# A change to a kernel

A Trainium2 kernel in Tile. Each change is traced through the code before it is run; then its result is given, and at the end why.

## The inputs

From the reference program:

~~~python
D_MODEL = 1024
BATCH = 1
SEQ = 512
DEPTH = 2
GLA_HEADS = 4
GLA_DK = 64
GLA_DV = 128
GLA_RANK = 16
GLA_TAU = 16.0
GLA_CHUNK = 64
DIFF_HEADS = 4
DIFF_DH = 64
DIFF_DV = 2 * DIFF_DH
Q_BLOCK = 128
REL_BUCKETS = 32
REL_MAX_DIST = 128
N_GROUPS = 4
EXPERTS_PER_GROUP = 8
N_EXPERTS = N_GROUPS * EXPERTS_PER_GROUP
TOP_K = 2
D_EXPERT = D_MODEL // 2
RMS_EPS = 1e-6
GLA_QK_W = GLA_HEADS * GLA_DK
GLA_V_W = GLA_HEADS * GLA_DV
DIFF_QK_W = DIFF_HEADS * 2 * DIFF_DH
DIFF_V_W = DIFF_HEADS * DIFF_DV
IN_SPLITS = (GLA_QK_W, GLA_QK_W, GLA_V_W, GLA_V_W, GLA_RANK, GLA_RANK,
             DIFF_QK_W, DIFF_QK_W, DIFF_V_W, D_MODEL, D_MODEL)
D_IN = GLA_QK_W * 2 + GLA_V_W * 2 + GLA_RANK * 2 + DIFF_QK_W * 2 + DIFF_V_W + D_MODEL * 2
kernel_name = 'hybrid_gla_diffattn_hmoe_encoder'
_drawn_inputs = setup_inputs
def setup_inputs(seed: int = 0) -> dict:
    key = jax.random.key(seed)
    ks = jax.random.split(key, 26)
    nrm = lambda k, shape, s: jax.random.normal(k, shape, jnp.float32) * s
    gain = lambda k, shape: 1.0 + 0.05 * jax.random.normal(k, shape, jnp.float32)
    D = D_MODEL
    return {
        'x': nrm(ks[0], (BATCH, SEQ, D), 1.0),
        'c': nrm(ks[1], (BATCH, D), 1.0),
        'w_ada': nrm(ks[2], (DEPTH, D, 6 * D), 0.5 * D ** -0.5),
        'b_ada': nrm(ks[3], (DEPTH, 6 * D), 0.01),
        'norm1_g': gain(ks[4], (DEPTH, D)),
        'norm2_g': gain(ks[5], (DEPTH, D)),
        'w_in': nrm(ks[6], (DEPTH, D, D_IN), D ** -0.5),
        'gla_w_up': nrm(ks[7], (DEPTH, 2, GLA_RANK, GLA_QK_W), GLA_RANK ** -0.5),
        'gla_b_up': nrm(ks[8], (DEPTH, 2, GLA_QK_W), 0.1),
        'gla_norm_g': gain(ks[9], (DEPTH, GLA_DV)),
        'diff_qnorm_g': gain(ks[10], (DEPTH, DIFF_DH)),
        'diff_knorm_g': gain(ks[11], (DEPTH, DIFF_DH)),
        'diff_lambda': nrm(ks[12], (DEPTH, 4, DIFF_DH), 0.1),
        'diff_subnorm_g': gain(ks[13], (DEPTH, DIFF_DV)),
        'rel_bias': nrm(ks[14], (REL_BUCKETS, DIFF_HEADS), 0.5),
        'w_branch_a': nrm(ks[15], (DEPTH, GLA_V_W, D), GLA_V_W ** -0.5),
        'w_branch_b': nrm(ks[16], (DEPTH, DIFF_V_W, D), DIFF_V_W ** -0.5),
        'w_out': nrm(ks[17], (DEPTH, D, D), D ** -0.5),
        'w_router_group': nrm(ks[18], (DEPTH, D, N_GROUPS), D ** -0.5),
        'b_router_group': nrm(ks[19], (DEPTH, N_GROUPS), 0.01),
        'w_router_expert': nrm(ks[20], (DEPTH, D, N_EXPERTS), D ** -0.5),
        'b_router_expert': nrm(ks[21], (DEPTH, N_EXPERTS), 0.01),
        'w_expert_in': nrm(ks[22], (DEPTH, N_EXPERTS, D, 2 * D_EXPERT), D ** -0.5),
        'w_expert_out': nrm(ks[23], (DEPTH, N_EXPERTS, D_EXPERT, D), D_EXPERT ** -0.5),
    }
def setup_inputs(seed=0):
    import zlib
    import numpy as np
    out = dict(_drawn_inputs(seed))
    spreads = {}
    factors = {'b_ada': 3.212,
     'gla_b_up': 5.709,
     'gla_norm_g': 4.387,
     'diff_qnorm_g': 8.0,
     'diff_knorm_g': 8.0,
     'diff_lambda': 5.984,
     'diff_subnorm_g': 4.096,
     'rel_bias': 2.711,
     'b_router_group': 8.0,
     'b_router_expert': 6.913}
    for name, (base, spread) in spreads.items():
        noise = np.random.default_rng([zlib.crc32(name.encode()), seed]).standard_normal(out[name].shape)
        drawn = base * np.exp(spread * noise) if base else spread * noise
        out[name] = __import__('jax').numpy.asarray(drawn.astype(out[name].dtype))
    for name, factor in factors.items():
        out[name] = (out[name] * factor).astype(out[name].dtype)
    return out
~~~

## The kernel

This version passes the check below. Parts that the changes do not touch are left out, as marked.

~~~python
import math
from contextlib import ExitStack
import concourse.bass as bass
import concourse.tile as tile
from concourse import mybir
from concourse.bass import ds
F32 = mybir.dt.float32
F32R = mybir.dt.float32r
BF16 = mybir.dt.bfloat16
I32 = mybir.dt.int32
U8 = mybir.dt.uint8
AF = mybir.ActivationFunctionType
ALU = mybir.AluOpType
AX = mybir.AxisListType
PSUM = bass.MemoryType.PSUM
DRAM = bass.MemoryType.DRAM
P = 128
D = 1024
S = 512
NT = S // P
KT = D // P
H = 4
NE = 32
CAP = 64
NSP = 16
NFIX = 4
NWIDE = 2
NPL = NE + NWIDE
# ... lines 29 to 34 left out
def build(tc, x_in, c_in, w_ada, b_ada, norm1_g, norm2_g, w_in, gla_w_up, gla_b_up, gla_norm_g,
          diff_qnorm_g, diff_knorm_g, diff_lambda, diff_subnorm_g, rel_bias,
          w_branch_a, w_branch_b, w_out, w_rg, b_rg, w_re, b_re, w1, w2, out, depth=2, dbg=None):
    nc = tc.nc
    top = ExitStack()
    def pool(name, side=None, space=None, bufs=1):
# ... lines 41 to 43 left out
        if space is not None:
# ... lines 45 to 48 left out
    wp = top.enter_context(pool("wp"))
    ps_m = top.enter_context(pool("ps_m", space=PSUM))
    ps_s = top.enter_context(pool("ps_s", space=PSUM))
    dr = top.enter_context(pool("dr", space=DRAM))
# ... lines 53 to 55 left out
    def s_bank(name):
        return ps_s.tile([P, 512], F32, tag="s", name=name, bufs=4)
    def const(shape, dt, name):
        return cp.tile(shape, dt, name=name, tag=name)
    ident = const([P, P], F32, "ident")
    nc.gpsimd.memset(ident, 0.0)
    nc.gpsimd.affine_select(ident, ident, pattern=[[-1, P]], compare_op=ALU.not_equal, fill=1.0,
# ... lines 63 to 74 left out
    for k, (step, chan, op) in enumerate([(1, -1, ALU.is_ge), (-1, 1, ALU.is_ge),
                                          (-1, 1, ALU.is_gt), (1, -1, ALU.is_gt)]):
        nc.gpsimd.affine_select(tri[:, k, :], tri[:, k, :], pattern=[[step, P]], compare_op=op, fill=0.0,
# ... lines 78 to 89 left out
    before = const([P, P], BF16, "before")
# ... lines 91 to 93 left out
    nc.gpsimd.affine_select(before, before, pattern=[[1, P]], compare_op=ALU.is_gt, fill=0.0,
                            base=0, channel_multiplier=-1)
    ip_cm = pool("ip")
    ip = ip_cm.__enter__()
    def iota(shape, name, pattern, base=0, chan=0):
        ti = ip.tile([P, 512], I32, tag="iota_i", name=f"{name}_i", bufs=2)
# ... lines 100 to 109 left out
    exp_no = slot_no[:, 0:NE]
    slot_1 = slot_no[:, 1:65]
    caps = iota([8], "caps", [[CAP, 8]], base=CAP)
    unit_no = slot_no[:, 0:NSP]
    pair_no = iota([8], "pair_no", [[2, 8]])
    tie = iota([NE], "tie", [[-1, NE]], base=NE - 1)
    nc.vector.tensor_scalar(tie[:, 0:NFIX], tie[:, 0:NFIX], float(1 << 20), None, op0=ALU.add)
    place = const([P, NPL], F32, "place")
    nc.vector.tensor_copy(place[:, 0:NFIX], exp_no[:, 0:NFIX])
    pv_ = place[:, NFIX:NFIX + 4 * NWIDE].rearrange("p (g c) -> p g c", c=4)
    for c_ in range(2):
# ... lines 121 to 126 stand in the diff
        rb = bp.tile([P, H * 32], F32, tag="acc", name="rb", bufs=2)
        nc.sync.dma_start(rb, rel_bias.rearrange("(o b) h -> o (b h)", o=1).broadcast_to([P, H * 32]))
        rb = rb.rearrange("p (b h) -> p h b", h=H)
        halves = []
        for half in range(2):
            F = wp.tile([P, H, 512], F32, tag="w", name=f"F{half}", bufs=NW)
            o = 512 * half - 511
            for (lo, b), (hi, _) in zip(BUCKETS[:-1], BUCKETS[1:]):
                lo, hi = max(lo, o), min(hi, o + 512)
                if lo < hi:
                    nc.scalar.activation(F[:, :, lo - o:hi - o], rb[:, :, b:b + 1].broadcast_to([P, H, hi - lo]), AF.Copy)
            if half == 1:
                nc.gpsimd.memset(F[:, :, 511:512], 0.0)
            halves.append(F)
        return halves
    def bias_store(halves):
        for half, F in enumerate(halves):
# ... lines 144 to 151 left out
    for l_ in range(2):
        nc.sync.dma_start(rows[24 + 32 * l_:56 + 32 * l_, :], b_ada[l_:l_ + 1, 0:4 * D].rearrange("o (k p) -> (o k) p", p=P))
# ... lines 154 to 157 left out
    p_ = s_bank("vecs_p")
    nc.tensor.transpose(p_[:, 0:88], rows[0:88, :], ident[0:88, 0:88])
    nc.vector.tensor_copy(vecs, p_[:, 0:88])
# ... lines 161 to 163 left out
    ct = pp.tile([P, KT], F32, name="ct")
# ... lines 165 to 168 left out
    gb = pp.tile([P, KT], F32, name="gb")
# ... lines 170 to 175 left out
    def ada_cols(l, j, tp, name):
        t = pp.tile([P, KT], F32, tag=name, name=name, bufs=1)
        v = tp.tile([P, D], F32, tag="bias", name=f"{name}_r", bufs=2)[0:KT, 0:P]
        nc.sync.dma_start(v, rows_d[j].rearrange("o (k p) -> (o k) p", p=P))
        p = s_bank(f"{name}_p")
        nc.tensor.transpose(p[:, 0:KT], v, ident[0:KT, 0:KT])
        nc.vector.tensor_tensor(t, p[:, 0:KT], bcol[:, l, 8 * j:8 * j + 8], op=ALU.add)
        return t
    rows_d = dr.tile([6, 1, D], F32, name="rows_d")
    def ada_ahead(l, j, ap, slot):
        acc = ap.tile([P, D], F32, tag="acc", name=f"acc{l}_{j}", bufs=2)
        for q in range(4):
            w = slot(f"wada{l}_{j}{q}").rearrange("p a n -> p (a n)").rearrange("p (k n) -> p k n", k=2)
# ... lines 189 to 195 left out
        def total():
            p = s_bank(f"acc{l}_{j}_p")
            for n in range(2):
                ns = slice(n * 512, (n + 1) * 512)
                nc.tensor.matmul(p[64 * n:64 * n + 1, :], ones[:, 0:1], acc[:, ns], start=True, stop=True)
            for n in range(2):
                ns, r_ = slice(n * 512, (n + 1) * 512), slice(64 * n, 64 * n + 1)
                nc.scalar.activation(acc[r_, ns], p[r_, :], AF.Copy)
# ... lines 204 to 212 left out
    def rstd_of(ss, n, tp):
# ... lines 214 to 218 left out
        yi = tp.tile([P, w_], I32, tag="rs_y", name="rs_y", bufs=1)
# ... lines 220 to 223 left out
        nc.vector.tensor_scalar(yi, ss.bitcast(I32), 1, None, op0=ALU.logical_shift_right)
# ... lines 225 to 239 left out
    def low_part(lo, src, hi, spare=None):
        flip[0] += 1
        if flip[0] % 4 == 0 if spare is None else spare:
# ... lines 243 to 249 left out
    def project(src, act, name, sp, natural, evac, ready=(), spare=0):
        nk = src.shape[0] // P
        banks = [mm_bank(f"{name}_b{j}") for j in range(4)]
        for q in range(nk // 4):
            w = ready[q] if q < len(ready) else load_w(src[q * 512:(q + 1) * 512].rearrange("(k p) n -> p k n", p=P), f"{name}_w{q}")
            for kk in range(4):
# ... lines 256 to 258 left out
                nc.scalar.activation(whi, w[:, kk, :], AF.Copy)
                low_part(wlo, w[:, kk, :], whi, k < spare if spare else None)
                ahi, alo = act(k)
                for j in range(4):
                    js = slice(j * P, (j + 1) * P)
# ... lines 264 to 269 left out
    xs = dr.tile([NT, P, D], F32, name="xs")
    x_src = x_in.rearrange("o (t p) d -> (o t) p d", p=P)
    shift = {0: pp.tile([P, KT], F32, name="shift0")}
    gain = {0: pp.tile([P, KT], F32, name="gain0")}
    first_ada, first_w = [], []
    ss0 = ap0.tile([P, NT], F32, name="ss0")
    def load_quarter(q):
        w = ap0.tile([P, KT, 2, 256], F32, tag="w0", name=f"wada0_q{q}", bufs=4)
        for a in range(2):
            for i, j in enumerate((1, 0)):
# ... lines 280 to 282 left out
        first_ada.append(w)
# ... lines 284 to 286 left out
    for q in range(4):
        load_quarter(q)
        if q % 2 == 0:
            w = wp.tile([P, 4, 512], F32, tag="w", name=f"qk0_w{q}", bufs=NW)
            first_w.append(w)
# ... lines 292 to 295 left out
    def add_quarter(q):
        acc = ap0.tile([P, 2, 256], F32, tag="acc", name=f"acc0_q{q}", bufs=2)
        for k in range(KT):
# ... lines 299 to 314 left out
    for l in range(depth):
        lam_init = 0.8 - 0.6 * math.exp(-0.3 * l)
        slot_h = lambda dt, nm: pp.tile([P, 512], dt, tag="h", name=nm, bufs=2 * KT)
# ... lines 318 to 329 left out
        with pool(f"n1_{l}") as n1:
            def across(k):
                p = s_bank(f"xT{l}_{k}")
                for t in range(NT):
                    src = xn[t // 2][:, t % 2, :] if l == 0 else x[:, t, :]
                    ins = nc.tensor.transpose(p[:, t * P:(t + 1) * P], src[:, k * P:(k + 1) * P], ident)
# ... lines 336 to 355 left out
                    xg_[k] = n1.tile([P, S], F32, tag="xg", name=f"xg{l}_{k}", bufs=KT)
# ... lines 357 to 367 left out
            def first_qk():
# ... lines 369 to 390 left out
                V, G = nc.vector, nc.gpsimd
# ... lines 392 to 530 left out
            th = g.tile([P, 512], F32, tag="on", name=f"th{l}_{j}", bufs=2)
# ... lines 532 to 542 left out
        def out_norm(po, gain, name, wpool, oT, h, nb):
            sq = wpool.tile([P, NT, P], F32, tag="on", name=f"{name}_sq", bufs=nb)
# ... lines 545 to 549 left out
            on = wpool.tile([P, NT, P], F32, tag="on", name=f"{name}_on", bufs=nb)
# ... lines 551 to 553 left out
            pt = s_bank(f"{name}_T")
# ... lines 555 to 558 left out
        def gla_decays(h):
            n_ = f"g{l}_{h}"
# ... lines 561 to 595 left out
        def gla_chunks(h, qdT, kiT, dec):
            n_ = f"g{l}_{h}"
# ... lines 598 to 626 left out
        def gla_out(h, qdT, aT, st, so):
            n_ = f"g{l}_{h}"
# ... lines 629 to 640 left out
        now = gla_decays(0)
# ... lines 642 to 652 left out
        for h in range(H):
            next_vector()
            got = gla_chunks(h, *now)
            next_vector()
            if h + 1 < H:
                now = gla_decays(h + 1)
# ... lines 659 to 679 left out
        nc.vector.tensor_reduce(le, lp, axis=AX.X, op=ALU.add)
# ... lines 681 to 700 left out
        for h in range(H):
            n_ = f"a{l}_{h}"
# ... lines 703 to 707 left out
            for c_ in range(2):
                cs = slice(h * P + 64 * c_, h * P + 64 * c_ + 64)
                for src, nm in ((dq, "q"), (dk, "k")):
                    pt = s_bank(f"{n_}_t{nm}{c_}")
                    nd = a.tile([P, NT, 2, 64], F32, tag="on", name=f"{n_}_{nm}n{c_}", bufs=5)
                    nc.vector.tensor_tensor(
                        nd, src[:, :, cs].rearrange("p t (o d) -> p t o d", o=1).broadcast_to([P, NT, 2, 64]),
                        ss8[:, 0 if nm == "q" else 1, :, 2 * h + c_].rearrange(
                            "p (t o d) -> p t o d", o=1, d=1).broadcast_to([P, NT, 2, 64]), op=ALU.mult)
                    for t in range(NT):
                        nc.tensor.transpose(pt[:, t * P:(t + 1) * P], nd[:, t].rearrange("p o d -> p (o d)"), ident)
                    hi_ = a.tile([P, S], F32R, tag=nm + "h", name=f"{n_}_{nm}h{c_}", bufs=2)
                    if nm == "q":
                        lo_ = a.tile([P, S], F32R, tag="ql", name=f"{n_}_ql{c_}", bufs=2)
                        nc.scalar.activation(hi_, pt, AF.Copy, scale=gqk)
                        nc.vector.scalar_tensor_tensor(lo_, pt, gqk, hi_.bitcast(F32), op0=ALU.mult, op1=ALU.subtract)
                        qh.append(hi_)
                        ql.append(lo_)
                    else:
                        nc.scalar.activation(hi_, pt, AF.Copy)
                        nc.vector.tensor_tensor(hi_[64:128], pt[64:128], hi_[64:128].bitcast(F32), op=ALU.subtract)
                        kk_.append(hi_)
            po = s_bank(f"{n_}_o")
            for qt in range(NT):
                m_ = f"{n_}_{qt}"
                mx = a.tile([P, 2], F32, tag="mx", name=f"{m_}_mx", bufs=3)
                sm = a.tile([P, 2], F32, tag="sm", name=f"{m_}_sm", bufs=3)
                es = []
                for c_ in range(2):
                    pl = s_bank(f"{m_}_l{c_}")
                    qs = slice(qt * P, (qt + 1) * P)
                    nc.tensor.matmul(pl, qh[c_][:, qs], kk_[c_], start=True, stop=False)
                    nc.tensor.matmul(pl, ql[c_][:, qs], kk_[c_], start=False, stop=True)
                    e = a.tile([P, S], F32, tag="e", name=f"{m_}_e{c_}", bufs=4)
# ... lines 742 to 746 left out
                    es.append(e)
# ... lines 748 to 751 left out
                pw = s_bank(f"{m_}_w")
                for k in range(NT):
                    nc.tensor.transpose(pw[:, k * P:(k + 1) * P], es[0][:, k * P:(k + 1) * P], ident)
                wT = a.tile([P, S], F32, tag="on", name=f"{m_}_wT", bufs=5)
                nc.scalar.activation(wT, pw, AF.Copy)
# ... lines 757 to 759 left out
            for i in range(2):
                obT[i][h] = slot_o(F32R, f"obT{l}_{i}{h}")
            out_norm(po, sbg.rearrange("p (o d) -> p o d", o=1).broadcast_to([P, NT, P]), f"{n_}_n", a, obT, h, 5)
        def gate(c0, dst, slot, name):
            for n in range(2):
# ... lines 765 to 767 left out
                project(w_in[l, :, c0 + 512 * n:c0 + 512 * (n + 1)], hact, f"{name}{l}_{n}", d1, False, evac)
        ta, tb, mh, ml = [None] * KT, [None] * KT, [None] * KT, [None] * KT
        gate(3104, ta, slot_b, "ga")
        for n in range(2):
# ... lines 772 to 774 left out
            project(w_branch_a[l, :, 512 * n:512 * (n + 1)], lambda k: (oaT[0][k], oaT[1][k]),
                    f"ya{l}_{n}", d1, False, evac)
# ... lines 777 to 793 left out
        for n in range(2):
            def evac(j, bank, n=n):
# ... lines 796 to 798 left out
                mh[k] = slot_a(F32R, f"mh{l}_{k}")
                ml[k] = (slot_a if k == 0 else slot_b)(F32R, f"ml{l}_{k}")
                nc.scalar.activation(mh[k], ta[k], AF.Copy)
                low_part(ml[k], ta[k], mh[k])
            project(w_branch_b[l, :, 512 * n:512 * (n + 1)], lambda k: (obT[0][k], obT[1][k]),
                    f"yb{l}_{n}", d1, False, evac)
        wr = rw.tile([P, KT, 36], F32, name="wr")
# ... lines 806 to 813 left out
        shT = e_.tile([P, KT, 36], F32, tag="tm", name=f"shT{l}", bufs=2)
        p = s_bank(f"brs{l}_p")
        nc.vector.tensor_tensor(shT, wr, sh2c.rearrange("p (k o) -> p k o", o=1).broadcast_to([P, KT, 36]), op=ALU.mult)
        nc.vector.tensor_reduce(brs, shT.rearrange("p k n -> p n k"), axis=AX.X, op=ALU.add)
# ... lines 818 to 831 left out
        R = ea.tile([P, NT, NE], F32, name="R")
        G = ea.tile([P, NT, NE], F32, name="G")
        turn_D = [0]
        def slot_D(dt, shape, name):
            turn_D[0] += 1
            return (ea if turn_D[0] % 2 else mp).tile(shape, dt, tag="Dt", name=name, bufs=1)
        def evac_x(n):
            def evac(j, bank):
                ns = slice(512 * n, 512 * (n + 1))
                tm = e_.tile([P, 512], F32, tag="tm", name=f"tm{l}_{n}{j}", bufs=2)
# ... lines 842 to 844 left out
        project(w_out[l, :, 0:512], lambda k: (mh[k], ml[k]), f"wo{l}_0", d1, True, evac_x(0))
        lgt = rw.tile([P, NT, 36], F32, name=f"lgt{l}", tag="lgt")
        ss = rw.tile([P, NT], F32, name=f"ss2_{l}", tag="ss2")
        hT, xG, hh, hl = ({} for _ in range(4))
        for what, t, n in ((hT, 0, 0), (hT, 1, 0), (hT, 2, 0), (hT, 3, 0), (xG, 0, 0), (xG, 0, 1), (hT, 0, 1), (hT, 1, 1),
                           (xG, 1, 0), (xG, 1, 1), (hT, 2, 1), (hT, 3, 1), (xG, 2, 0), (xG, 2, 1), (xG, 3, 0), (xG, 3, 1)):
            what[t, n] = slot_h(F32, f"{'hT' if what is hT else 'xG'}{l}_{t}{n}n")
        lg0 = rw.tile([P, NT, 36], F32, name=f"lg0_{l}", tag="lg0")
        ssh = rw.tile([P, 2, NT], F32, name=f"ssh_{l}", tag="ssh")
        def scaled(t, n):
            ns = slice(512 * n, 512 * (n + 1))
            nc.scalar.activation(hT[t, n], x[:, t, ns], AF.Square, accum_out=ssh[:, n, t:t + 1])
            nc.vector.tensor_tensor(xG[t, n], x[:, t, ns], G2[:, ns], op=ALU.mult)
        def turned(t, n):
            pt = s_bank(f"hT{l}_{t}{n}p")
            for k in range(4):
                ins = nc.tensor.transpose(pt[:, k * P:(k + 1) * P], xG[t, n][:, k * P:(k + 1) * P], ident)
                if n:
                    tc.keep_in_program_order(ins)
            nc.scalar.activation(hT[t, n], pt, AF.Copy)
        def route(pr, t, n):
            for k in range(4):
                ins = nc.tensor.matmul(pr, hT[t, n][:, k * P:(k + 1) * P], wr[:, 4 * n + k, :], start=(k == 0), stop=(k == 3))
                if n:
                    tc.keep_in_program_order(ins)
# ... lines 870 to 872 left out
        def logits(t):
            pr = s_bank(f"router{l}_{t}")[:, 0:36]
            route(pr, t, 1)
            nc.vector.tensor_tensor(lgt[:, t, :], pr, lg0[:, t, :], op=ALU.add)
            nc.vector.scalar_tensor_tensor(lgt[:, t, :], lgt[:, t, :], ss[:, t:t + 1], brs, op0=ALU.mult, op1=ALU.add)
        def normed(t):
            for n in range(2):
                ns = slice(512 * n, 512 * (n + 1))
                if t < 2:
                    hn = xG[t, n]
                    nc.vector.scalar_tensor_tensor(hn, xG[t, n], ss[:, t:t + 1], sh2[:, ns], op0=ALU.mult, op1=ALU.add)
                else:
# ... lines 885 to 890 stand in the diff
                nc.gpsimd.tensor_tensor(hl[t, n], hn, hh[t, n].bitcast(F32), op=ALU.subtract)
        tt = nc.vector.tensor_tensor
        rmax = lambda o, i: nc.vector.tensor_reduce(o, i, axis=AX.X, op=ALU.max)
        rsum = lambda o, i: nc.vector.tensor_reduce(o, i, axis=AX.X, op=ALU.add)
        bc3 = lambda ap, n: ap.rearrange("p (t o) -> p t o", o=1).broadcast_to([P, ap.shape[1], n])
        row3 = lambda ap, nt, n: ap.rearrange("p (o n) -> p o n", o=1).broadcast_to([P, nt, n])
        in_groups = lambda ap: ap.rearrange("p t (g e) -> p t g e", g=4)
        def both(a, b):
# ... lines 899 to 901 left out
        def assign(a, b, make, before_it):
            nt = b - a
            vt = lambda nm, n, dt=F32: make(nt * n, nm, dt).rearrange("p (t n) -> p t n", t=nt)
            def first_max(dst, val, top, n, tmp, nm):
                tt(tmp, val, bc3(top, n), op=ALU.is_equal)
                tt(tmp, tmp, row3(down8[:, 8 - n:8], nt, n), op=ALU.mult)
                mx_ = make(nt, nm)
# ... lines 909 to 915 left out
            es_, ev = in_groups(vt(f"es_{a}", 32)), vt(f"ev{a}", 8)
            tt(es_, in_groups(lgt[:, a:b, 4:36]), both(ohg, ev)[0], op=ALU.mult)
            rsum(ev, es_.rearrange("p t g e -> p t e g"))
# ... lines 919 to 927 left out
            Mh = vt(f"Mh{a}", NE, BF16)
# ... lines 929 to 931 left out
        def counts(d):
            a, Mhs = d["a"], d["Mh"]
            d["bank"] = bank = s_bank(f"rank{l}_{a}")
            for t in range(a, a + 2):
                o_ = bank[:, (t - a) * NE:(t - a + 1) * NE]
# ... lines 937 to 939 left out
        def ranks(d, R_):
            nc.vector.scalar_tensor_tensor(R_, d["bank"][:, 0:2 * NE].rearrange("p (t e) -> p t e", t=2), 1.0, d["all"],
                                           op0=ALU.add, op1=ALU.mult)
        def gates(d, G_):
            a, make, ohg, t8 = d["a"], d["make"], d["ohg"], d["t8"]
            ge = d["t4"]
            tt(ge, d["gl"], bc3(d["gm"], 4), op=ALU.subtract)
            nc.scalar.activation(ge, ge, AF.Exp)
            pg = make(2, f"pg{a}")
            rsum(pg, ge)
            nc.vector.reciprocal(pg, pg)
            ex = d["mk"]
            tt(ex, d["ev"], bc3(d["m1"], 8), op=ALU.subtract)
            nc.scalar.activation(ex, ex, AF.Exp)
            se, p2 = make(2, f"se{a}"), make(2, f"p2{a}")
            rsum(se, ex)
            nc.vector.reciprocal(se, se)
            tt(p2, d["m2"], d["m1"], op=ALU.subtract)
            nc.scalar.activation(p2, p2, AF.Exp)
            tt(p2, p2, se, op=ALU.mult)
            den = make(2, f"den{a}")
            tt(den, se, p2, op=ALU.add)
            nc.vector.reciprocal(den, den)
            tt(den, den, pg, op=ALU.mult)
            tt(se, se, den, op=ALU.mult)
            tt(p2, p2, den, op=ALU.mult)
            gk = d["e2"]
            tt(gk, d["oh1"], bc3(se, 8), op=ALU.mult)
            tt(t8, d["oh2"], bc3(p2, 8), op=ALU.mult)
            tt(gk, gk, t8, op=ALU.add)
            tt(in_groups(G_), *both(ohg, gk), op=ALU.mult)
        def one_hot(D_, R_, n):
            return nc.vector.tensor_tensor(
                D_.rearrange("p (e s) -> p e s", e=n),
                R_.rearrange("p (e o) -> p e o", o=1).broadcast_to([P, n, CAP]),
                slot_1.rearrange("p (o s) -> p o s", o=1).broadcast_to([P, n, CAP]), op=ALU.is_equal)
        def gather_into(bank, k, D_, W, ts):
            for t in ts:
                for kk in range(2):
                    n_, k_ = divmod(k + kk, 4)
                    cs = slice(k_ * P, (k_ + 1) * P)
                    o_ = bank[:, kk * W:(kk + 1) * W]
                    ins = nc.tensor.matmul(o_, hh[t, n_][:, cs], D_[t], start=(t == 0 and kk == 0), stop=False)
                    if t < 2:
                        tc.keep_in_program_order(ins)
                    nc.tensor.matmul(o_, hl[t, n_][:, cs], D_[t], start=False, stop=(t == NT - 1 and kk == 1))
# ... lines 986 to 989 left out
        for q in (1, 0):
            w = load_w(w_out[l, q * 512:(q + 1) * 512, 512:1024].rearrange("(k p) n -> p k n", p=P), f"wo{l}_1w{q}")
            for kk in range(4):
# ... lines 993 to 999 left out
                nc.scalar.activation(whi, w[:, kk, :], AF.Copy)
# ... lines 1001 to 1003 left out
        def products(j, lo, hi):
            js = slice(j * P, (j + 1) * P)
            for i in range(lo, hi):
                k = (i + 4) % KT
                three(banks[j], (mh[k][:, js], ml[k][:, js]), wo[k], i == 0, i == KT - 1)
            if hi == KT:
# ... lines 1010 to 1012 left out
        if dbg == "mix":
            for j in range(NT):
                products(j, 0, KT)
        else:
            pr0 = s_bank(f"router{l}_h")
            early = lambda t: route(pr0[:, t * 36:(t + 1) * 36], t, 0)
# ... lines 1019 to 1022 left out
            early(0)
            early(1)
# ... lines 1025 to 1027 left out
            early(2)
            early(3)
# ... lines 1030 to 1043 left out
            early = assign(0, 2, lambda n, nm, dt=F32: ea.tile([P, n], dt, name=nm), [])
            D0 = slot_D(F32R, [P, NT, 256], f"D{l}_0")
            gbank = {}
            def begin(k):
                gbank[k] = mm_bank(f"m{l}_0_g{k}")
                gather_into(gbank[k], k, [D0[:, 0, :], D0[:, 1, :]], 256, (0, 1))
# ... lines 1050 to 1054 left out
            counts(early)
            products(3, 7, 8)
            ranks(early, R[:, 0:2])
            for t in range(2):
                hot = one_hot(D0[:, t, :], R[:, t, 0:4], 4)
# ... lines 1060 to 1079 left out
        m_cm = pool(f"m_{l}")
        m = m_cm.__enter__()
        tok_no = m.tile([P, S], F32, name="tok_no")
        oh_p = m.tile([P, NPL, NE], F32, name="oh_p")
        eid = m.tile([P, NPL], I32, name="eid")
        oh_u = m.tile([P, NSP, NE], F32, name="oh_u")
        base = m.tile([P, NSP], F32, name="base")
        uid = m.tile([P, NSP], I32, name="uid")
        npair = m.tile([P, 1], I32, name="npair")
# ... lines 1089 to 1091 left out
        mp = mp_cm.__enter__()
        tok_i = mp.tile([P, S], I32, tag="Sm", name=f"tok_i{l}", bufs=2)
        nc.gpsimd.iota(tok_i, pattern=[[1, S]], base=1, channel_multiplier=0)
        nc.gpsimd.tensor_copy(tok_no, tok_i)
        late = assign(2, 4, lambda n, nm, dt=F32: r.tile([P, n], dt, name=nm), early["Mh"])
        counts(late)
        pk_ = late["bank"]
        for t in range(NT):
            nc.tensor.matmul(pk_[:, 2 * NE:3 * NE], ones_h, late["Mh"][t], start=(t == 0), stop=(t == NT - 1))
        normed(2)
        normed(3)
        ranks(late, R[:, 2:4])
        def select(oh, n, name):
            picked = []
            for src, nm in ((R, "R"), (G, "G")):
                t2 = mp.tile([P, 4, NT, NE], F32, tag="t2", name=f"{name}_t2{nm}", bufs=1)[:, 0:n]
                nc.vector.tensor_tensor(t2, src.rearrange("p (o t) e -> p o t e", o=1).broadcast_to([P, n, NT, NE]),
                                        oh.rearrange("p n (o e) -> p n o e", o=1).broadcast_to([P, n, NT, NE]), op=ALU.mult)
                d = mp.tile([P, 4, NT], F32, tag="c" + nm, name=f"{name}_c{nm}", bufs=2)[:, 0:n]
                nc.vector.tensor_reduce(d, t2, axis=AX.X, op=ALU.add)
                picked.append(d.rearrange("p n t -> p t n"))
            return picked
        def order():
# ... lines 1115 to 1121 stand in the diff
            rsum(rk, sq_)
            tt(oh_p, across(rk, NPL), along(place, NPL), op=ALU.is_equal)
            ef = r.tile([P, NPL], F32, name="ef")
            for p0, n in ((NPL - NE, NE), (0, NPL - NE)):
                tt(sq_[:, 0:n], oh_p[:, p0:p0 + n], across(exp_no, n), op=ALU.mult)
                rsum(ef[:, p0:p0 + n], sq_[:, 0:n])
            nc.vector.tensor_copy(eid, ef)
            ext, un = r.tile([P, NE], F32, name="ext"), r.tile([P, NE], F32, name="un")
            nc.vector.tensor_scalar(ext, rk, float(NFIX), float(CAP), op0=ALU.is_ge, op1=ALU.mult)
            nc.vector.tensor_scalar(un, rk, float(NFIX + NWIDE), None, op0=ALU.is_lt)
            tt(ext, ext, un, op=ALU.mult)
            tt(cnt, cnt, ext, op=ALU.subtract)
            u3 = mp.tile([P, NE, 8], F32, tag="Sm", name=f"u3_{l}", bufs=2)
            tt(u3, cnt.rearrange("p (e o) -> p e o", o=1).broadcast_to([P, NE, 8]),
               caps.rearrange("p (o k) -> p o k", o=1).broadcast_to([P, NE, 8]), op=ALU.is_gt)
            rsum(un, u3)
            ca, cb = r.tile([P, NE], F32, name="ca"), r.tile([P, NE], F32, name="cb")
            nc.vector.tensor_copy(ca, un)
            sft = 1
            while sft < NE:
                nc.vector.tensor_copy(cb[:, 0:sft], ca[:, 0:sft])
                tt(cb[:, sft:NE], ca[:, sft:NE], ca[:, 0:NE - sft], op=ALU.add)
                ca, cb = cb, ca
                sft *= 2
            ue = lambda ap: ap.rearrange("p (o e) -> p o e", o=1).broadcast_to([P, NSP, NE])
            uj = lambda ap: ap.rearrange("p (j o) -> p j o", o=1).broadcast_to([P, NSP, NE])
# ... lines 1148 to 1153 left out
            nc.vector.tensor_scalar(base, base, 1.0, float(CAP), op0=ALU.add, op1=ALU.mult)
            tt(oh_u, ue(exp_no), uj(uf), op=ALU.is_equal)
            uq = mp.tile([P, NSP, NE], F32, tag="Sm", name=f"uq_{l}", bufs=2)
# ... lines 1157 to 1160 left out
            nc.vector.tensor_scalar(uf, uf, float(NE - 1), None, op0=ALU.min)
            nc.vector.tensor_copy(uid, uf)
            u8 = r.tile([P, 8], F32, name="u8")
            nc.vector.tensor_scalar(u8, pair_no, ca[:, NE - 1:NE], None, op0=ALU.is_lt)
            nf = r.tile([P, 1], F32, name="nf")
            rsum(nf, u8)
            nc.vector.tensor_copy(npair, nf)
        def holds(Gc, n, name):
            tgs = mp.tile([P, NT, 10], F32R, tag="tgs", name=f"{name}_tgs", bufs=2)
            nc.vector.tensor_copy(tgs[:, :, 0], tok_id)
            nc.vector.tensor_copy(tgs[:, :, 1], tok_id)
# ... lines 1172 to 1194 stand in the diff
        def place_for(name):
            n = turn[0]
            turn[0] += 1
            pl, tag, nb = first_tags[n] if n < len(first_tags) else tags[(n - len(first_tags)) % len(tags)]
            return pl.tile([P, 2, D], F32, tag=tag, name=name, bufs=nb)
        def part(wd, e, rs, cs, t_):
            v = t_.rearrange("p a d -> p (a d)").rearrange("p (k n) -> p k n", n=cs.stop - cs.start)
            if isinstance(e, int):
# ... lines 1203 to 1207 left out
        def ahead(wd, e, name):
            held = {}
            def rows(k, n):
                q = k // 2
                if q not in held:
                    held[q] = part(wd, e, slice(q * 256, (q + 1) * 256), slice(0, D), place_for(f"{name}{q}"))
                return held[q][:, k % 2, 512 * n:512 * (n + 1)]
            return rows
        def by_columns(wd, e, name):
            held = {}
            def rows(k, n):
                if n not in held:
                    held[n] = part(wd, e, slice(0, 512), slice(512 * n, 512 * (n + 1)), place_for(f"{name}{n}"))
                return held[n][:, k, :]
            return rows
        def one_by_one(wd, e, buf):
            def rows(k, n):
                if n == 0:
                    nc.sync.dma_start(buf, wd[l][ds(e, 1), k * P:(k + 1) * P, :].rearrange("e p n -> p (e n)"))
# ... lines 1227 to 1240 stand in the diff
                        steps.pop(0)()
                    self.pgu = [mm_bank(f"{name}_gu{n_}") for n_ in range(2)]
                pgu = self.pgu
                for k in range(lo, hi):
                    if steps and k and k % 2 == 0:
                        steps.pop(0)()
                    ws = [[w(k, n_) for w in self.w1s] for n_ in range(2)]
                    for n_ in range(2):
                        for i, h_ in enumerate(self.hs):
                            nc.tensor.matmul(pgu[n_][h_, :], xg[:, k, d0 + h_.start:d0 + h_.stop],
# ... lines 1251 to 1265 stand in the diff
                nc.scalar.activation(self.h, pgu[0], AF.Silu)
                nc.vector.scalar_tensor_tensor(self.h, self.h, gt, pgu[1], op0=ALU.mult, op1=ALU.mult)
            def turn(self):
                ph = s_bank(f"{self.name}_hT")
                for k in range(4):
                    nc.tensor.transpose(ph[:, k * P:(k + 1) * P], self.h[:, k * P:(k + 1) * P], ident)
                self.hT = mp.tile([P, 512], F32, tag="hTe", name=f"{self.name}_hTe", bufs=2)
                nc.scalar.activation(self.hT, ph, AF.Copy)
            def result(self):
# ... lines 1275 to 1277 left out
                if self.split:
# ... lines 1279 to 1281 left out
                for n, k, i in order_:
                    h_ = self.hs[i]
                    nc.tensor.matmul(py[n][h_, :], self.hT[:, k * P + h_.start:k * P + h_.stop],
                                     self.w2s[i](k, n), start=(k == 0), stop=(k == 3))
                for n in range(2):
                    self.parted(py, n)
            def parted(self, py, n):
                ym = sh2
                if n == 0:
                    y = mp.tile([P, 2, D], F32R, tag="y", name=f"{self.name}_y", bufs=2)
                    self.yh, self.yl = y[:, 0, :], y[:, 1, :]
                ns = slice(512 * n, 512 * (n + 1))
                nc.vector.tensor_tensor(ym[:, ns], py[n], g2b[:, ns], op=ALU.mult)
                nc.scalar.activation(self.yh[:, ns], ym[:, ns], AF.Copy)
                if self.split:
                    nc.vector.tensor_tensor(self.yl[:, ns], ym[:, ns], self.yh[:, ns].bitcast(F32), op=ALU.subtract)
                else:
                    low_part(self.yl[:, ns], ym[:, ns], self.yh[:, ns])
            def add(self, t, n):
                ns = slice(512 * n, 512 * (n + 1))
                pc_ = s_bank(f"{self.name}_c{t}{n}")
                nc.tensor.matmul(pc_, self.Sm[:, t * P:(t + 1) * P], self.yh[:, ns], start=True, stop=False)
                nc.tensor.matmul(pc_, self.Sm[:, t * P:(t + 1) * P], self.yl[:, ns], start=False, stop=True)
                nc.vector.tensor_tensor(x[:, t, ns], x[:, t, ns], pc_, op=ALU.add)
            def combine(self, ts):
# ... lines 1307 to 1330 stand in the diff
            return [weights(p_, s_, [0] if big and s_ == 0 else [2 * s_, 2 * s_ + 1]) for s_ in range(n // 2)]
        def weights(p_, s_, cs):
            es_ = [p_ + c if p_ < NFIX else nc.sync.value_load(eid[0:1, p_ + c:p_ + c + 1], min_val=0, max_val=NE - 1) for c in cs]
# ... lines 1334 to 1340 stand in the diff
                with tc.For_i(0, n_more, 1) as it:
                    nm = f"m{l}_d"
                    es_ = [nc.sync.value_load(uid[0:1, ds(it * 2 + i, 1)], min_val=0, max_val=NE - 1) for i in range(2)]
                    Rc, Gc = select(oh_u[:, ds(it * 2, 2), :], 2, nm)
# ... lines 1345 to 1365 stand in the diff
                        for w in u.w2s:
                            w(k, 0)
                    us[1].hidden(0, 2)
                elif u.split:
                    u.hidden(0, 4)
                    last.combine(range(NT))
                    u.hidden(4)
# ... lines 1373 to 1392 stand in the diff
            ns = slice(512 * n, 512 * (n + 1))
            for t in range(NT):
                last.add(t, n)
                dst = xs[t] if l + 1 < depth else out[0, t * P:(t + 1) * P, :]
                nc.sync.dma_start(dst[:, ns], x[:, t, ns])
        mp_cm.__exit__(None, None, None)
        r_cm.__exit__(None, None, None)
        m_cm.__exit__(None, None, None)
# ... lines 1401 to 1415 left out
def kernel(**inputs):
# ... lines 1417 to 1421 left out
    for name in _INS:
        a = _np.ascontiguousarray(inputs[name])
        arrays[f"in_{name}_dram"] = a
        args.append(nc.dram_tensor(f"in_{name}_dram", a.shape, mybir.dt.from_np(a.dtype), kind="ExternalInput").ap())
    for i, (shape, dtype) in enumerate(_OUTS):
        args.append(nc.dram_tensor(f"out_{i}_dram", shape, mybir.dt.from_np(_np.dtype(dtype)),
# ... lines 1428 to 1432 left out
~~~

## The check

Each version is built for the chip and then run in the instruction-level simulator with its race detector on. The run must end, and the outputs must be finite and agree with the reference within bounds. A version can fail by a data race, a semaphore race, a deadlock, NaN or inf, wrong values, a read of memory that it has not written, or a refusal by the build. The simulator fills memory that was never written with NaN and refuses most reads of bytes that still belong to an earlier tile. Tile gives a tile its slot at its first write; tiles of one tag take their slots in the order in which the code first writes them, while other ready work may be reordered; a deadlock over slots is found when the kernel is built. The race detector takes semaphore waits and drains, with what follows from them, as order. Queue order serves between TensorE's matmuls and transposes, except in the row-tile case below; on another engine it does not order a compute instruction's write after an earlier compute instruction's read, whatever the distance. It also counts as data races, when nothing orders them, two engines on one PSUM bank and 32-partition quadrant, reads included; two matmuls from different row tiles of one tiling mode into one bank and quadrant; and two Pool instructions in which different Q7 cores both read or both write the same 16 partitions, the cores being counted from each operand's start partition. A wait on an engine's compute instruction covers its earlier compute instructions. Most reads of SBUF or PSUM bytes last written under another tensor's name are refused, padding included.

## Change 1, to the kernel above

~~~diff
--- before.py
+++ after.py
@@ -121,6 +121,12 @@
         nc.vector.tensor_copy(pv_[:, :, c_], exp_no[:, NFIX:NFIX + NWIDE])
     nc.vector.tensor_copy(pv_[:, :, 2:4], exp_no[:, NFIX + NWIDE:NFIX + 3 * NWIDE].rearrange("p (g c) -> p g c", c=2))
     nc.vector.tensor_copy(place[:, NFIX + 4 * NWIDE:NPL], exp_no[:, NFIX + 3 * NWIDE:NE])
+    hrow = [[dr.tile([S + 1, 512], F32, name=f"hrow{l_}_{n}") for n in range(2)] for l_ in range(2)]
+    zt = ip.tile([P, 512], I32, tag="iota_i", name="zeros", bufs=2).bitcast(F32)
+    nc.gpsimd.memset(zt, 0.0)
+    for l_ in range(2):
+        for n in range(2):
+            nc.gpsimd.dma_start(hrow[l_][n][0:1, :], zt[0:1, :])
     ip_cm.__exit__(None, None, None)
     skew = dr.tile([H, P, SPAN], F32, name="skew")
     def bias_table(bp):
@@ -885,6 +891,7 @@
                     hn = mp.tile([P, 512], F32, tag="sg", name=f"hn{l}", bufs=2) if t == NT - 1 and n else xG[t, n]
                     nc.scalar.activation(hn, xG[t, n], AF.Copy, scale=ss[:, t:t + 1])
                     nc.gpsimd.tensor_tensor(hn, hn, sh2[:, ns], op=ALU.add)
+                nc.gpsimd.dma_start(hrow[l][n][1 + t * P:1 + (t + 1) * P, :], hn)
                 hh[t, n] = slot_h(F32R, f"hh{l}_{t}{n}")
                 hl[t, n] = slot_h(F32R, f"hl{l}_{t}{n}")
                 nc.scalar.activation(hh[t, n], hn, AF.Copy)
@@ -1115,7 +1122,7 @@
             cnt, key, rk = (r.tile([P, NE], F32, name=nm) for nm in ("cnt", "key", "rk"))
             nc.vector.tensor_copy(cnt, pk_[:, 2 * NE:3 * NE])
             nc.vector.scalar_tensor_tensor(key, cnt, float(NE), tie, op0=ALU.mult, op1=ALU.add)
-            sq_ = slot_D(F32, [P, NE, NE], f"sq_{l}")
+            sq_ = mp.tile([P, NE, NE], F32, tag="Dt", name=f"sq_{l}", bufs=1)
             across = lambda ap, n: ap.rearrange("p (o e) -> p o e", o=1).broadcast_to([P, n, NE])
             along = lambda ap, n: ap.rearrange("p (e o) -> p e o", o=1).broadcast_to([P, n, NE])
             tt(sq_, across(key, NE), along(key, NE), op=ALU.is_gt)
@@ -1172,23 +1179,50 @@
             nc.vector.tensor_copy(tgs[:, :, 2:2 + n], Gc)
             nc.vector.tensor_tensor(tgs[:, :, 2 + n:2 + 2 * n], Gc, tgs[:, :, 2:2 + n].bitcast(F32), op=ALU.subtract)
             return tgs
-        def gather(Rc, n, name, steps=None):
+        def hots(Rc, n, name, ts, Dt=None):
+            Dt = Dt if Dt is not None else slot_D(F32R, [P, NT, 256], f"{name}_D")
+            for t in ts:
+                ins = one_hot(Dt[:, t, 0:n * CAP], Rc[:, t, :], n)
+            return Dt, ins
+        def gather(n, name):
             W = n * CAP
-            begun = 2 if steps is not None else 0
-            Dt = D0 if begun else slot_D(F32R, [P, NT, 256], f"{name}_D")
-            for t in range(begun, NT):
-                ins = one_hot(Dt[:, t, 0:W], Rc[:, t, :], n)
             xg = mp.tile([P, KT, 256], F32, tag="xg", name=f"{name}_x", bufs=2)
             def step(k):
-                pg_ = gbank[k] if begun else s_bank(f"{name}_g{k}")
-                gather_into(pg_, k, [Dt[:, t, 0:W] for t in range(NT)], W, range(begun, NT))
+                pg_ = gbank[k]
+                gather_into(pg_, k, [D0[:, t, 0:W] for t in range(NT)], W, range(2, NT))
                 nc.scalar.activation(xg[:, k:k + 2, 0:W], pg_[:, 0:2 * W].rearrange("p (k s) -> p k s", k=2), AF.Copy)
-            if steps is None:
-                for k in range(0, KT, 2):
-                    step(k)
-            else:
-                steps += [lambda k=k: step(k) for k in range(0, KT, 2)]
-            return Dt, xg, ins
+            return xg, [lambda k=k: step(k) for k in range(0, KT, 2)]
+        def marks(Dt, tgs, n, s_, name):
+            d0 = P * s_
+            pi = s_bank(f"{name}_i")
+            for t in range(NT):
+                nc.tensor.matmul(pi[:, 0:2 + 2 * n], Dt[:, t, d0:d0 + P], tgs[:, t, 0:2 + 2 * n], start=(t == 0), stop=(t == NT - 1))
+            tok = mp.tile([P, 1], F32, tag="tok", name=f"{name}_tok", bufs=4)
+            gt = mp.tile([P, 1], F32, tag="gt", name=f"{name}_gt", bufs=4)
+            nc.vector.tensor_copy(tok, pi[:, 0:1])
+            for i in range(2):
+                g0, h_ = 2 + 2 * s_ + i, slice(64 * i, 64 * i + 64)
+                nc.vector.tensor_reduce(gt[h_], pi[h_, g0:g0 + n + 1:n], axis=AX.X, op=ALU.add)
+            return tok, gt
+        def fetch(tok, name):
+            idx = mp.tile([P, 1], I32, tag="idx", name=f"{name}_idx", bufs=2)
+            nc.vector.tensor_copy(idx, tok)
+            rows_ = []
+            for n_ in range(2):
+                rows_.append(slot_h(F32, f"{name}_r{n_}"))
+                nc.gpsimd.indirect_dma_start(out=rows_[n_], out_offset=None, in_=hrow[l][n_],
+                                             in_offset=bass.IndirectOffsetOnAxis(ap=idx, axis=0))
+            return rows_
+        def bring(got, name):
+            xg = mp.tile([P, KT, 256], F32, tag="xg", name=f"{name}_x", bufs=2)
+            for s_, (_, _, rows_) in enumerate(got):
+                for n_ in range(2):
+                    pt = s_bank(f"{name}_xT{s_}{n_}")
+                    for k in range(4):
+                        nc.tensor.transpose(pt[:, k * P:(k + 1) * P], rows_[n_][:, k * P:(k + 1) * P], ident)
+                    nc.scalar.activation(xg[:, 4 * n_:4 * n_ + 4, s_ * P:(s_ + 1) * P],
+                                         pt.rearrange("p (k s) -> p k s", k=4), AF.Copy)
+            return xg
         turn = [0]
         tags = [(wa, "wa", NWA)] * NWA + [(wb, "wb", NWB)] * NWB + [(wp, "w", NW)] * NW
         first_tags = tags[:NWA] + tags[-NW:] + tags[NWA:NWA + NWB] + [(mp, "xg", 2), (mp, "y", 2), (mp, "y", 2)]
@@ -1227,14 +1261,13 @@
                 return buf[:, 512 * n:512 * (n + 1)]
             return rows
         class Slots:
-            def __init__(self, w1s, w2s, got, s_, name, split=False):
+            def __init__(self, w1s, w2s, s_, name, split=False):
                 self.split = split
-                self.w1s, self.w2s, self.got, self.s_, self.name = w1s, w2s, got, s_, name
+                self.w1s, self.w2s, self.s_, self.name = w1s, w2s, s_, name
                 ne = len(w1s)
                 self.hs = [slice(i * P // ne, (i + 1) * P // ne) for i in range(ne)]
             def hidden(self, lo=0, hi=KT):
-                Dt, xg, tgs, n = self.got
-                d0, name = P * self.s_, self.name
+                xg, d0, name = self.xg, P * self.s_, self.name
                 if lo == 0:
                     if steps:
                         steps.pop(0)()
@@ -1251,15 +1284,9 @@
                                              ws[n_][i], start=(k == 0), stop=(k == KT - 1))
                 if hi < KT:
                     return
-                pi = s_bank(f"{name}_i")
-                for t in range(NT):
-                    nc.tensor.matmul(pi[:, 0:2 + 2 * n], Dt[:, t, d0:d0 + P], tgs[:, t, 0:2 + 2 * n], start=(t == 0), stop=(t == NT - 1))
-                tok = mp.tile([P, 1], F32, tag="tok", name=f"{name}_tok", bufs=2)
-                gt = mp.tile([P, 1], F32, tag="gt", name=f"{name}_gt", bufs=2)
-                nc.vector.tensor_copy(tok, pi[:, 0:1])
-                for i in range(2):
-                    g0, h_ = 2 + 2 * self.s_ + i, slice(64 * i, 64 * i + 64)
-                    nc.vector.tensor_reduce(gt[h_], pi[h_, g0:g0 + n + 1:n], axis=AX.X, op=ALU.add)
+                if self.marks is None:
+                    self.marks = marks(D0, tgs0, 4, self.s_, name)
+                tok, gt = self.marks
                 self.Sm = mp.tile([P, S], F32R, tag="Sm", name=f"{name}_S", bufs=2)
                 nc.vector.tensor_scalar(self.Sm, tok_no, tok, None, op0=ALU.is_equal)
                 self.h = mp.tile([P, 512], F32, tag="sg", name=f"{name}_sg", bufs=2)
@@ -1307,24 +1334,16 @@
                 for t in ts:
                     for n in range(2):
                         self.add(t, n)
-        def group(p_):
+        def start(p_):
             nm = f"m{l}_{p_}"
             n = min(4, NPL - p_)
-            if p_ < NFIX:
-                Rc, Gc = R[:, :, 0:4], G[:, :, 0:4]
-            else:
-                Rc, Gc = select(oh_p[:, p_:p_ + n, :], n, nm)
-            big = NFIX <= p_ < NFIX + 4 * NWIDE
-            if big:
+            Rc, Gc = select(oh_p[:, p_:p_ + n, :], n, nm)
+            if NFIX <= p_ < NFIX + 4 * NWIDE:
                 nc.vector.tensor_scalar(Rc[:, :, 1], Rc[:, :, 1], float(CAP), None, op0=ALU.subtract)
-            *got, ins = gather(Rc, n, nm, steps if p_ < NFIX else None)
-            if p_ < NFIX:
-                with tc.issue_after(ins.ins):
-                    gates(early, G[:, 0:2])
-                    gates(late, G[:, 2:4])
-                    order()
-            got = (*got, holds(Gc, n, nm), n)
-            return got
+            return hots(Rc, n, nm, range(NT))[0], holds(Gc, n, nm), n, nm
+        def find(Dt, tgs, n, nm):
+            got = [marks(Dt, tgs, n, s_, f"{nm}{s_}") for s_ in range(n // 2)]
+            return [(*m_, fetch(m_[0], f"{nm}{s_}")) for s_, m_ in enumerate(got)]
         def passes(p_):
             n = min(4, NPL - p_)
             big = NFIX <= p_ < NFIX + 4 * NWIDE
@@ -1334,7 +1353,7 @@
             nm = f"m{l}_{p_}{s_}"
             return Slots([ahead(w1, e, f"{nm}_w1{i}") for i, e in enumerate(es_)],
                          [(by_columns if p_ + 2 >= NPL else ahead)(w2, e, f"{nm}_w2{i}") for i, e in enumerate(es_)],
-                         None, s_, nm, p_ + 2 >= NPL)
+                         s_, nm, p_ + 2 >= NPL)
         def rest():
             n_more = nc.values_load(npair[0:1, 0:1], min_val=0, max_val=8)
             with tc.If(n_more > 0):
@@ -1345,21 +1364,34 @@
                     for i in range(2):
                         nc.vector.tensor_scalar(Rc[:, :, i], Rc[:, :, i], base[:, ds(it * 2 + i, 1)], None, op0=ALU.subtract)
                     bufs = (G2, mp.tile([P, 2, D], F32, tag="y", name=f"{nm}_w", bufs=2)[:, 0, :])
+                    got = find(hots(Rc, 2, nm, range(NT))[0], holds(Gc, 2, nm), 2, nm)
                     u = Slots([one_by_one(w1, e, b) for e, b in zip(es_, bufs)],
-                              [one_by_one(w2, e, b) for e, b in zip(es_, bufs)], (*gather(Rc, 2, nm)[:2], holds(Gc, 2, nm), 2), 0, nm)
+                              [one_by_one(w2, e, b) for e, b in zip(es_, bufs)], 0, nm)
+                    u.xg, u.marks = bring(got, nm), got[0][:2]
                     u.hidden()
                     u.turn()
                     u.result()
                     u.combine(range(NT))
         steps = []
         groups = [0, 12, 4, 16, 20, 8, 24, 28, 32]
-        todo, us = group(groups[0]), passes(groups[0])
+        _, ins = hots(R[:, :, 0:4], 4, f"m{l}_0", range(2, NT), D0)
+        with tc.issue_after(ins.ins):
+            gates(early, G[:, 0:2])
+            gates(late, G[:, 2:4])
+            order()
+        tgs0 = holds(G[:, :, 0:4], 4, f"m{l}_0")
+        xg, steps = gather(4, f"m{l}_0")
+        us = passes(groups[0])
+        for u in us:
+            u.xg, u.marks = xg, None
         last = None
         for gi in range(len(groups)):
-            for u in us:
-                u.got = todo
             now = us
             for s_, u in enumerate(now):
+                more_ = s_ == len(now) - 1 and gi + 1 < len(groups)
+                if more_:
+                    nxt = start(groups[gi + 1])
+                mid = lambda: find(*nxt) if more_ else None
                 if gi == 0 and s_ == 0:
                     u.hidden()
                     for k in (0, 2):
@@ -1373,20 +1405,24 @@
                     u.turn()
                     last = None
                 else:
-                    u.hidden(2 if gi == 0 else 0)
+                    u.hidden(2 if gi == 0 else 0, 5)
+                    got = mid()
+                    u.hidden(5)
                 if last:
                     last.combine((0, 1))
                 if not u.split:
                     u.turn()
                 if last:
                     last.combine((2, 3))
-                if s_ == len(now) - 1 and gi + 1 < len(groups):
+                if more_:
                     us = passes(groups[gi + 1])
                     if gi == 5:
                         for w, k in [(w, k) for k in (0, 2) for w in u.w2s] + [(w, k) for k in (0, 2) for w in us[0].w1s]:
                             w(k, 0)
                         rest()
-                    todo = group(groups[gi + 1])
+                    xg = bring(got, f"m{l}_{groups[gi + 1]}")
+                    for s2, v in enumerate(us):
+                        v.xg, v.marks = xg, got[s2][:2]
                 u.result()
                 last = u
         for n in range(2):
~~~

### Trace

1. The hunks, in order.
- Four DRAM tiles `hrow[l_][n]` of [513, 512] f32; tile `zt` of tag `iota_i` (pool `ip`, bufs=2), memset on GpSimd; four GpSimd DMAs zero row 0.
- `normed`: a GpSimd DMA stores `hn` into rows `1 + t*P` to `1 + (t+1)*P` of `hrow[l][n]`.
- `order`: `sq_` fixed in `mp`, tag `Dt`, bufs=1; `turn_D` no longer advances here.
- `gather` replaced by `hots`, `gather` (group 0 only), `marks` (`tok`, `gt` bufs 2 to 4), `fetch` (`idx`, two `slot_h` tiles of tag `h`, indirect DMA), `bring` (tag `s` banks, tag `xg`).
- `Slots.__init__` drops `got`; `hidden` reads `self.xg`, `self.marks`.
- `group` becomes `start` and `find`; `weights` drops `None`.
- `rest` uses `find` and `bring` in the `For_i`.
- Main loop: `start` moves before the last pass, `find` after k=4, `bring` after `rest()`.

2. Is every row of `hrow` written before it is gathered? Row 0 comes from `zt[0:1, :]`. Rows 1 to 512 come from `normed(t)` for t = 0..3 and n = 0, 1: t=0 gives 1:129, t=3 gives 385:513, the last row of `S + 1`. The index is `pi[:, 0:1]`, the one-hot sum of `tok_id`; an empty slot gives 0, the zero row. `tok_id` is defined in omitted lines; `is_equal` against `tok_no` (iota `base=1`) fixes it at 1..512 for the combine, so the index stays within 0..512. Stores and gathers name the same Tile DRAM tile, so Tile orders them.

3. Operand legality. `indirect_dma_start` is on GpSimd, which the Trainium skill, page DMA: Bandwidth & Descriptors, gives as the engine for indirect transfers; source and destination are both f32, no cast; repeated source rows are allowed. `idx` is an I32 copy of an integer below 2^24, in SBUF. `tok` is read from PSUM by VectorE. The transposes write 4×128 fp32 columns, one bank. The copy into `xg[:, 4n:4n+4, s_*P:(s_+1)*P]` has shape [P, 4, 128] on both sides, and `hidden` reads columns `d0 = P*s_`, which match.

4. Tag `Dt`: does the changed parity block a slot? `turn_D`: `D0` is call 1 in `ea`. `sq_` sits in `mp`. `start(12)` is call 2, `mp`; its first write follows `order()`, whose last use of `sq_` is `rsum(ef...)`, all earlier. `start(4)` is call 3, `ea`, waiting on `D0`, last read by `marks` of group 0 pass 1. `start(16)` is call 4, and so on: 20→5, 8→6, 24→7 (`ea`), `rest` 8 (`mp`), 28→9, 32→10. Each `Dt` is last read in `find`, in the same pass as its `start`, so every slot is released by earlier code. Ten calls per layer keep `D0` of layer 1 on `ea`.

5. Tag `tgs`, bufs=2. At gi=0, s_=1, `start(12)` takes the second slot while `tgs0` holds the first until `hidden(5)`. `start(4)` reuses a slot whose tile is long read. At gi=5, `tgs` of group 24 is finished by `find` before `rest()`; `holds` inside the loop has room.

6. Tags `tok`, `gt`, bufs=4. Order of first writes in group 0: pass 0 (A), `find(12)` (B, C), pass 1 in `hidden(5)` (D): four, A already read. `find(4)` at gi=1, s_=1 writes E, F after k=4: A and D are read, B was read in `hidden(5)` of s_=0, C is live until `hidden(5)`. Live count C, E, F = 3. At gi=5 the two of group 24 are held across `rest()`, and the loop takes one more: 3 of 4. No shortage.

7. Tag `h`, bufs=16. `hh` and `hl` are 8 + 8 tiles; the last readers of those of t = 2, 3 are the gather steps of group 0. `steps` holds four closures (k = 0, 2, 4, 6), two popped in `hidden` at `lo == 0` and one each at k = 2 and 4 of gi=0, s_=0. All come before the first `fetch` in program order and none depends on it, so the four `rows_` tiles get slots. In the old code `rest` read `hh`; now nothing later does. Across `rest()` four row tiles are held and two more are taken: 6 of 16.

8. Tag `xg`, bufs=2, per layer. The weight tile of `first_tags` index NWA+NW+NWB takes a slot as before. Group 0's `xg` is first written in `step(0)`. `bring` stands where `group` stood, after `passes` and `rest()`, so the number and order of `xg` tiles are those of the old `gather`. At gi=5, `xg` of group 8 is last read by `hidden(5)` before the `If`; `xg` of group 24 is made after it; the loop's own `xg` finds a slot. Whether the `xg`-tag weight tile is released in time depends on NWA, NW, NWB, which are left out; its position among the `place_for` calls is untouched by the diff, since `passes` and the `w(k, n)` order are kept.

9. Tag `s`, bufs=4. `late["bank"]` is live until `order()` copies `cnt`. `pi` is now taken in the middle of `hidden`, whose accumulators come from `mm_bank`, a different pool; each `pi` is read at once by VectorE only. The `pg_` banks of tag `s` and their ScalarE readers go, and `pt` in `bring` is read by ScalarE only. Up to four `pt` per `bring` take banks of tag `s`, with TensorE writes in program order. The indirect DMAs feeding them depend on `marks`, on the stores to `hrow` and on slots of tag `h` freed by earlier code; no cycle forms. The accumulation in `pgu` split as k = 0..4 and 5..7 keeps `start=(k == 0)`, and `pi` lives in another bank, so its `start` clears no bits of `pgu`.

10. Loop by hand. gi=0, s_=0: `more_` false, `hidden()` computes `marks(D0, tgs0, 4, 0)`, and `us[1].hidden(0, 2)` has `xg` set. gi=0, s_=1: `hidden(2, 5)`, `find`, `hidden(5)` with `marks` None for `D0`. Middle passes with s_=0 set `got = None`, after the previous `got` was consumed by `bring`. gi=7, s_=1: `start(32)` has n = min(4, 34−32) = 2, one pass, `got[0]`. gi=8: `split` is true (32+2 ≥ 34), `more_` false, `marks` already set. In `marks`, `g0:g0+n+1:n` selects the high and low gate columns as before.

11. Name checks on reads. `hn` is `xG[t, n]` or the `sg` tile, read under its own name; the added DMA read only delays release of those slots, and the `hh`, `hl` tiles written next wait on it. For t=3, n=1 `hn` is in tag `sg`, so the slot scarcity of tag `h` is as before. `zt` is fully memset before its DMAs, and `ip` closes after them. Values: gathered rows are exact fp32 `hn`, in place of hi plus lo. SBUF growth is a few [P, 1] tiles.

12. Weighing. No certain fault appears. The riskiest new access is the indirect gather from `hrow[l][n_]`, including inside `For_i`; it is closed by the store `dma_start(hrow[l][n][1 + t * P:...], hn)` on the same tracked tile and by the zero row. Remaining risk lies in slot handling across the `If` and in builder rules for the indirect DMA. The forecast is a pass.

Verdict before the run: it passes the check (chance of passing: 66 in 100).

### Result

The version passed the check.

## Why change 1 passed

A near version deadlocked:

~~~text
DeadlockException: Deadlock detected!
Tile m0_4_tgs_5197 (needed by I-5198, InstTensorCopy from kernel.py::1177) is waiting for a slot of tag 'tgs' of pool 'mp_0' (bufs=2); all of that tag's slots are held by m0_0_tgs_4653, m0_12_tgs_4827.
Tile m0_12_D_4822 (needed by I-4823, InstTensorTensor from kernel.py::979) is waiting for a slot of tag 'Dt' of pool 'ea_0' (bufs=1); all of that tag's slots are held by D0_0_4329.
Tile m0_20_t2G_5889 (needed by I-5890, InstTensorTensor from kernel.py::1115) is waiting for a slot of tag 't2' of pool 'mp_0' (bufs=1); all of that tag's slots are held by m0_20_t2R_5885.
[cut]
~~~

From that version to this one:

~~~diff
--- before.py
+++ after.py
@@ -1123,5 +1123,5 @@
             nc.vector.tensor_copy(cnt, pk_[:, 2 * NE:3 * NE])
             nc.vector.scalar_tensor_tensor(key, cnt, float(NE), tie, op0=ALU.mult, op1=ALU.add)
-            sq_ = slot_D(F32, [P, NE, NE], f"sq_{l}")
+            sq_ = mp.tile([P, NE, NE], F32, tag="Dt", name=f"sq_{l}", bufs=1)
             across = lambda ap, n: ap.rearrange("p (o e) -> p o e", o=1).broadcast_to([P, n, NE])
             along = lambda ap, n: ap.rearrange("p (e o) -> p e o", o=1).broadcast_to([P, n, NE])
~~~

The tightest place is tag `Dt`, which has one slot in `ea` and one in `mp`. The rule comes from the code: `slot_D` takes `ea if turn_D[0] % 2 else mp`. `D0` is call 1, in `ea`. The change moves `start(groups[gi + 1])` ahead of the last pass, so at gi=0, s_=1 the one-hot tile of group 12 is written while `D0` is still needed by `marks(D0, tgs0, 4, self.s_, name)` in `u.hidden(5)`.

The line `sq_ = mp.tile([P, NE, NE], F32, tag="Dt", ...)` keeps this right. It does not advance `turn_D`, so group 12 is call 2 and lands in `mp`. There it waits only for `sq_`, whose last reader in `order()` is earlier.

In the near version `sq_ = slot_D(...)` is call 2, so group 12 is call 3, in `ea`. The message shows it: `m0_12_D_4822` waits for `Dt` of `ea_0`, held by `D0_0_4329`. The message does not name the link that closes the cycle. The printed code supplies one: each `marks` call takes a bank `pi` of tag `s`, and tiles of one tag are first written in code order. The `pi` banks of `find`, whose matmuls read the new tile, come before the `pi` bank whose matmuls release `D0`. The `tgs` and `t2` lines are likely downstream stalls.

The kernel before the change also had `sq_ = slot_D(...)`. There `group(groups[gi + 1])` came after the last pass's `hidden`, so `D0` was already released. The deadlock is found at build, so no program results.

The trace in hindsight. Step 4 decided it: it counted the `slot_D` calls and placed `start(12)` at call 2 in `mp`, which is the line the near version lacks. The recount holds, with ten calls per layer. The last sentence of step 4 gives a false reason: `D0` of layer 1 is on `ea` because `turn_D = [0]` stands inside the layer loop, not because the count is ten.

Step 7 is incomplete in "In the old code `rest` read `hh`": the printed `gather_into` also reads `hl[t, n_]`, so old `rest` read both. The conclusion stands.

Step 2 inferred the range of `tok_id` from left-out lines. Step 8 rested on NWA, NW and NWB, and step 9 on `mm_bank` being in a separate pool.

The pass settles the doubts of step 12: the build accepts the indirect DMA and the slots held across the `If`. Nothing was run on the chip.

To carry over. When a change moves a tile's first write earlier, or adds or removes a call to a helper that alternates between bufs=1 pools, recount the calls. For each tile, check that the last reader of the slot's previous holder does not have to wait for a reader of the new tile, as it does when both first write tiles of one tag and the reader of the new tile comes first in the code.
